# A change to a kernel

A Trainium2 kernel in Tile. Each change is traced through the code before it is run; then its result is given, and at the end why.

## The inputs

From the reference program:

~~~python
D_MODEL = 1024
BATCH = 1
SEQ = 512
DEPTH = 2
MIX_WIDTH = 2 * D_MODEL
HEAD_DIM = 64
BLOCK = 128
SWA_HEADS = (MIX_WIDTH // 4) // HEAD_DIM
SWA_KV_HEADS = SWA_HEADS // 4
SWA_WINDOW = 128
FOX_HEADS = (MIX_WIDTH // 4) // HEAD_DIM
SSM_HEAD_DIM = 64
SSM_HEADS = (MIX_WIDTH // 2) // SSM_HEAD_DIM
SSM_GROUPS = 2
SSM_STATE = 128
SSM_CONV = 4
SSM_CHUNK = 128
MEM_TOKENS = 256
MEM_HEADS = 4
MEM_HEAD_DIM = D_MODEL // MEM_HEADS
ROPE_THETA = 10000.0
EPS = 1e-6
NEG_INF = -1e30
SWA_W = SWA_HEADS * HEAD_DIM
SWA_KV_W = SWA_KV_HEADS * HEAD_DIM
FOX_W = FOX_HEADS * HEAD_DIM
SSM_W = SSM_HEADS * SSM_HEAD_DIM
SSM_BC_W = SSM_GROUPS * SSM_STATE
SSM_CONV_W = SSM_W + 2 * SSM_BC_W
IN_SPLITS = (SWA_W, SWA_KV_W, SWA_KV_W, SWA_W,
             FOX_W, FOX_W, FOX_W, FOX_HEADS, FOX_W,
             SSM_W, SSM_CONV_W, SSM_HEADS)
IN_W = SWA_W + 2 * SWA_KV_W + SWA_W + 4 * FOX_W + FOX_HEADS + SSM_W + SSM_CONV_W + SSM_HEADS
GRID_W = 64
CTX_LEN = 256
NA_HEADS = 6
def setup_inputs(seed=0):
    out = dict(first_inputs(seed))
    for name, value in second_inputs(seed + 1).items():
        if name != "x":
            out[name + "_2"] = value
    return out
def setup_inputs(seed=0):
    import zlib
    import numpy as np
    out = dict(_drawn_inputs(seed))
    spreads = {}
    factors = {'swa_sinks': 8.0,
     'ssm_norm_w': 2.934,
     'norm_xq_w': 8.0,
     'norm_mem_w': 8.0,
     'ctx_2': 2.879,
     'na_q_norm_2': 8.0,
     'na_k_norm_2': 8.0,
     'na_rpb_2': 6.704,
     'hg_norm_2': 2.961}
    for name, (base, spread) in spreads.items():
        noise = np.random.default_rng([zlib.crc32(name.encode()), seed]).standard_normal(out[name].shape)
        drawn = base * np.exp(spread * noise) if base else spread * noise
        out[name] = jnp.asarray(drawn.astype(out[name].dtype))
    for name, factor in factors.items():
        out[name] = (out[name] * factor).astype(out[name].dtype)
    return out
~~~

## The kernel

This version passes the check below. Parts that the changes do not touch are left out, as marked.

~~~python
import math
from contextlib import ExitStack, contextmanager
import numpy as np
import concourse.bass as bass
import concourse.tile as tile
from concourse import mybir
F32 = mybir.dt.float32
F32R = mybir.dt.float32r
BF = mybir.dt.bfloat16
I32 = mybir.dt.int32
U32 = mybir.dt.uint32
U8 = mybir.dt.uint8
AF = mybir.ActivationFunctionType
OP = mybir.AluOpType
AX = mybir.AxisListType
PSUM = bass.MemoryType.PSUM
P = 128
D = 1024
T = 512
KT = D // P
DEPTH = 2
NEG = -1.0e30
BIG = 1.0e37
EPS = 1e-6
O_QA, O_KA, O_VA, O_GA = 0, 512, 640, 768
O_QB, O_KB, O_VB, O_FB, O_GB = 1280, 1792, 2304, 2816, 2824
O_Z, O_XBC, O_DT = 3336, 4360, 5896
PAIR = [h for j in range(4) for h in (j, 4 + j)]
def _pieces(w, nf=1):
    k, n = w.shape
    c = nf * P
    return np.ascontiguousarray(w.reshape(k // P, P, n // c, c).transpose(2, 1, 0, 3).reshape(n // c, P, -1))
def _cols(v):
    return np.ascontiguousarray(v.reshape(-1, P).T)
def _bc(v):
    return np.ascontiguousarray(np.broadcast_to(v.reshape(1, -1), (P, v.size)))
def _heads(base, order, hd=64):
    return np.concatenate([np.arange(base + h * hd, base + (h + 1) * hd) for h in order])
def _const1():
    i = np.arange(P)
    f = np.float32
    pos = np.arange(T, dtype=f)
    inv = (1.0 / (f(10000.0) ** (np.arange(0, 64, 2, dtype=f) / f(64)))).astype(f)
    ang = (pos[:, None] * inv[None, :]).astype(f)
    cos = np.cos(ang.astype(np.float64)).astype(f).T
    sin = np.sin(ang.astype(np.float64)).astype(f).T
    c = {}
    c["up"] = (i[:, None] <= i[None, :]).astype(f)
    c["ls"] = (i[:, None] > i[None, :]).astype(f)
    prev = np.where(i[None, :] > i[:, None], 0, NEG).astype(f)
    cur = np.where(i[None, :] <= i[:, None], 0, NEG).astype(f)
    b = {"band0": np.concatenate([np.full_like(cur, NEG), cur, prev, cur], 1),
         "band": np.concatenate([prev, cur, prev, cur], 1), "caus": cur, "idb": np.eye(P, dtype=f)}
    c["causT"] = np.where(i[None, :] >= i[:, None], 0, NEG).astype(f)
    c["sgn"] = np.tile(np.concatenate([-np.ones(8), np.ones(16)]).astype(f)[None], (P, 1))
    sel = np.zeros((P, 24), f)
# ... lines 57 to 60 left out
    rope = np.concatenate([np.tile(cos, (4, 1)), np.tile(np.concatenate([-sin, sin], 0), (2, 1))], 1)
    return c, b, np.ascontiguousarray(rope)
def _pack(c):
    off, o = {}, 0
    for k, v in c.items():
        off[k] = (o, v.shape[1])
        o += v.shape[1]
    return np.ascontiguousarray(np.concatenate(list(c.values()), 1)), off
def _layout(inp):
    g = {k: np.asarray(v) for k, v in inp.items()}
    A = {}
    A["x"] = g["x"][0]
    A["mem"] = g["mem"][0]
    c, b, rope = _const1()
    A["constb"], boff = _pack(b)
    A["rope1"] = rope
    xbc = O_XBC
    ftiles = np.concatenate([
        np.arange(O_VA, O_VA + 128), np.arange(O_VB, O_VB + 512),
        np.arange(O_KA, O_KA + 128), _heads(O_QA, PAIR), _heads(O_GA, PAIR),
        np.arange(O_KB, O_KB + 512), np.arange(O_QB, O_QB + 512), np.arange(O_GB, O_GB + 512),
        np.arange(xbc + 1024, xbc + 1536), np.arange(xbc, xbc + 1024), np.arange(O_Z, O_Z + 1024),
    ])
    ncols = np.concatenate([np.arange(O_FB, O_FB + 8), np.arange(O_DT, O_DT + 16)])
    vec, vec2, c2 = {}, {}, {}
    _layout2(g, A, vec2, c2)
    c2["id"] = np.eye(P, dtype=np.float32)
    A["const1"], coff = _pack(c)
    A["const2"], coff2 = _pack(c2)
    for l in range(DEPTH):
        w = g["w_in"][l]
        A[f"w_f{l}"] = _pieces(w[:, ftiles])
        w24 = np.concatenate([w[:, ncols], np.zeros((D, 8), w.dtype)], 1)
        A[f"w_s{l}"] = np.ascontiguousarray(w24.reshape(KT, P, 32).transpose(1, 0, 2).reshape(P, -1))
        wo = g["w_out"][l]
        wo = np.concatenate([wo[_heads(0, PAIR)], wo[512:]], 0)
        for n, (r0, r1, nf) in enumerate(((0, 512, 2), (512, 1024, 2), (1024, 2048, 1))):
            A[f"w_o{l}{n}"] = _pieces(wo[r0:r1], nf)
        for m in ("mq", "mk", "mv", "mo"):
            A[f"w_{m}{l}"] = _pieces(g["w_" + m][l])
        vec[f"nmix{l}"] = _cols(g["norm_mix_w"][l])
        vec[f"nxq{l}"] = _cols(g["norm_xq_w"][l])
        vec[f"nmem{l}"] = _cols(g["norm_mem_w"][l])
        vec[f"nssm{l}"] = _cols(g["ssm_norm_w"][l])
        vec[f"b24{l}"] = _bc(np.concatenate([g["b_forget"][l], g["dt_bias"][l]]))
        vec[f"sink{l}"] = _bc(g["swa_sinks"][l][PAIR])
        vec[f"alog{l}"] = _bc(g["a_log"][l])
        cw = np.concatenate([g["conv_w"][l], g["conv_b"][l][None]], 0)
        cw = np.concatenate([cw[:, 1024:], cw[:, :1024]], 1)
        vec[f"conv{l}"] = np.ascontiguousarray(cw.reshape(5, 12, P).transpose(2, 1, 0).reshape(P, 60))
        vec[f"dsk{l}"] = np.ascontiguousarray(np.repeat(g["d_skip"][l], 64).reshape(8, P).T)
    vec["fnw"] = vec2["fnw2"] = _cols(g["final_norm_w"])
    A["vec1"], voff = _pack(vec)
# ... lines 114 to 118 left out
NACOL = np.arange(64)
NA_WS = np.clip(NACOL - 8, 0, 48)
NA_KS = [0, 8, 24, 32]
LV = (1, 2, 4, 8, 16)
NAORD = np.concatenate([np.arange(16), np.arange(32, 48), np.arange(16, 32), np.arange(48, 64)])
def _const2():
    f = np.float32
    i = np.arange(P)
    t = np.arange(T)
    inv = (f(10000.0) ** (-np.arange(16, dtype=f) / f(16))).astype(f)
    ar = ((t // 64).astype(f)[:, None] * inv).astype(f).astype(np.float64)
    ac = ((t % 64).astype(f)[:, None] * inv).astype(f).astype(np.float64)
    cos = np.concatenate([np.cos(ar), np.cos(ac)] * 4, 1).astype(f).T
    sin = np.concatenate([-np.sin(ar), -np.sin(ac), np.sin(ar), np.sin(ac)] * 2, 1).astype(f).T
    mask = np.zeros((P, 4, 32, 8), f)
    for j in range(4):
# ... lines 135 to 137 left out
        mask[:, j] = np.where(np.repeat(ok, 8, 0)[:, :, None], 0, NEG)
    d = {"ind2": (i[:, None] // 64 == np.arange(2)[None]).astype(f)}
    s, u = np.arange(P)[:, None] % 32, np.arange(32)[None]
    ms = []
    for m in LV:
        ms.append((s // (2 * m) == u // (2 * m)) & ((s % (2 * m) < m) != (u % (2 * m) < m)))
    d["id32"] = (s == u).astype(f)
    c = {"cos2": np.ascontiguousarray(cos), "sin2": np.ascontiguousarray(sin), "namask": mask.reshape(P, 1024),
         "hmask": np.ascontiguousarray(np.concatenate(ms, 1).astype(f))}
    return c, d
def _rpb(r):
    ci, ri = np.arange(P) // 8, np.arange(P) % 8
    u, rk = np.arange(48), np.arange(8)
    dr = rk[None, None, :] - ri[:, None, None] + 7
    dc = np.clip(u[None, :, None] - 16 - ci[:, None, None] + 15, 0, 30)
    return np.ascontiguousarray(r[:, dr, dc].transpose(1, 0, 2, 3).reshape(P, 6 * 384))
def _layout2(g, A, vec, cst):
    cp, d = _const2()
    cst.update(d)
    A.update(cp)
    A["ctx_in"] = g["ctx_2"][0]
    vec["cc"] = np.ascontiguousarray(
        np.stack([_cols(g["c_2"][0]), _cols(g["c_ctx_2"])], 2).reshape(P, 16))
    lb = g["hg_lb_logits_2"]
    vec["lbl"] = np.concatenate([_cols(lb[d_, l]) for l in range(2) for d_ in range(2)], 1)
    for l in range(DEPTH):
        w = g["w_in_2"][l]
        fc = [np.arange(768, 1152)]
        fc += [_heads(o, range(6)).reshape(6, 64)[:, NAORD].reshape(-1) for o in (384, 0)]
        fc += [np.arange(o + ft * P, o + ft * P + P) for ft in range(3) for o in (1152, 1536, 1920, 2688)]
        fc += [np.arange(2304, 2688), np.arange(3584, 3840), np.arange(3328, 3584), np.arange(3072, 3328)]
        A[f"v_f{l}"] = _pieces(w[:, np.concatenate(fc)])
        A[f"v_o{l}0"] = _pieces(g["w_out_2"][l][:384], 2)
        A[f"v_o{l}1"] = _pieces(g["w_out_2"][l][768:], 2)
        A[f"v_o{l}2"] = _pieces(g["w_out_2"][l][384:768], 2)
        A[f"wm{l}"] = np.ascontiguousarray(
            g["w_mod_2"][l].reshape(8, P, 3, 4, 2, 256).transpose(2, 4, 0, 1, 3, 5).reshape(48, P, 1024))
        A[f"rpb{l}"] = _rpb(g["na_rpb_2"][l])
        wr = np.concatenate([g["w_router_2"][l], np.zeros((D, 16), w.dtype)], 1)
        A[f"wr{l}"] = np.ascontiguousarray(wr.reshape(KT, P, 32).transpose(1, 0, 2).reshape(P, -1))
        for nm, key in (("eg", "w_exp_gate_2"), ("eu", "w_exp_up_2")):
            A[f"{nm}{l}"] = np.ascontiguousarray(
                g[key][l].reshape(16, 2, 4, P, 512).transpose(0, 1, 3, 2, 4).reshape(32, P, 2048))
        A[f"ed{l}"] = np.ascontiguousarray(
            g["w_exp_down_2"][l].reshape(16, 4, P, 2, 512).transpose(0, 3, 2, 1, 4).reshape(32, P, 2048))
        vec[f"bm{l}"] = _cols(g["b_mod_2"][l])
        vec[f"n1{l}"] = _cols(g["norm1_w_2"][l])
        vec[f"n2{l}"] = _cols(g["norm2_w_2"][l])
        for nm, key in (("q", "na_q_norm_2"), ("k", "na_k_norm_2")):
            vec[f"w{nm}{l}"] = np.ascontiguousarray(np.tile(g[key][l][NAORD], 2)[:, None])
        vec[f"hgn{l}"] = np.ascontiguousarray(np.tile(g["hg_norm_2"][l], 2)[:, None])
        vec[f"cw2{l}"] = np.ascontiguousarray(
            g["conv_w_2"][l].reshape(3, 2, P).transpose(2, 1, 0).reshape(P, 6))
EW = 11
FILL_NA = (0, 1) * 6
FILL_H = (1, (0, 1, 0, 1, 0, 1, 0), 1, 0)
def feat(x):
    return [x[:, k] for k in range(KT)]
class _K:
    def __init__(self, ctx, tc, A, off, boff):
        self.tc, self.nc, self.A = tc, tc.nc, A
        self.n = self.ns = 0
        self.off, self.boff = off, boff
        self.packs = {}
        self.queue, self.early, self.post = [], [], []
        self.side, self.due = iter(()), 0
        e = ctx.enter_context
        self.pools = {"one": e(tc.tile_pool(name="p_one", bufs=1)),
                      "y": e(tc.tile_pool(name="p_y", bufs=8, reuse_waits="tile"))}
        self.ps = e(tc.tile_pool(name="ps", bufs=1, space=PSUM))
        self.ps_bufs = {"g": 2, "s": 2, "t": 2, "o": 1, "a": 1}
    @contextmanager
    def scope(self, **bufs):
        self.ns += 1
        with ExitStack() as st:
            for nm, n in bufs.items():
                self.pools[nm] = st.enter_context(self.tc.tile_pool(name=f"p{self.ns}_{nm}", bufs=n, reuse_waits="tile"))
            yield
        for nm in bufs:
            del self.pools[nm]
    def nm(self, base="t"):
        self.n += 1
        return f"{base}_{self.n}"
    def tl(self, tag, shape, dt=F32):
        return self.pools[tag].tile(shape, dt, name=self.nm(tag), tag=tag)
    def one(self, name, shape, dt=F32):
        return self.pools["one"].tile(shape, dt, name=name, tag=name)
    def sm(self, name, shape, dt=F32):
        return self.pools["sm"].tile(shape, dt, name=self.nm(name), tag=name)
    def s1(self, name, shape, dt=F32):
        return self.pools["s1"].tile(shape, dt, name=self.nm(name), tag=name)
    def pt(self, tag, shape=None, dt=F32):
        return self.ps.tile(shape or [P, 512], dt, name=self.nm("ps" + tag), tag=tag, bufs=self.ps_bufs[tag])
    def pack(self, pool, *names):
        for n in names:
            t = self.pools[pool].tile([P, self.A[n].shape[1]], F32, name=n + "_sb", tag=n)
            self.nc.sync.dma_start(t, self.A[n])
            self.packs[n] = t
    def c(self, k):
        n, o, w = self.off[k]
        return self.packs[n][:, o:o + w]
    v = c
    def consts(self):
        nc = self.nc
        self.pack("one", "const2", "vec2")
        self.idf = self.c("id")
        self.onesf = self.one("onesf", [P, P])
        nc.vector.memset(self.onesf, 1.0)
    def consts1(self):
        self.pack("s1", "const1", "vec1")
        w = self.A["constb"].shape[1]
        cb = self.s1("cstb", [P, w], BF)
        self.nc.gpsimd.dma_start(cb, self.A["constb"])
        self.band0b, self.bandb, self.causb, self.idb, selb = (cb[:, o:o + n] for o, n in self.boff.values())
        self.selb = selb[:72]
    def rsqrt(self, ss, n, scale, out=None):
        a = self.s1("rq_a", [P, 36])[:, :n]
        self.nc.vector.tensor_scalar(a, ss, scale, EPS, OP.mult, OP.add)
        return self.newton(a, n, out)
# ... lines 257 to 272 left out
        vec, act = self.nc.vector, self.nc.scalar
# ... lines 274 to 291 left out
    def to_feat(self, src, nt, dst, tag, ss=None):
# ... lines 293 to 308 left out
    def sums(self, x, nt, w=None, tag="ac"):
        acc = None
        wait = None
        def push(k=None):
            nonlocal acc, wait
            if k is None and tag == "ac":
                return acc, wait
            if wait is not None and wait is not acc:
                self.nc.vector.tensor_tensor(acc, acc, wait, OP.add)
            if k is None:
                return (acc,)
            sq = self.tl(tag if acc is None else "t", [P, 512])[:, :nt * P]
            acc = sq if acc is None else acc
            self.nc.scalar.activation(sq, x[k], AF.Square, scale=1.0 if w is None else w[:, k:k + 1])
            wait = sq
        return push
    def all_sums(self, x, nt, tag="ac"):
        push = self.sums(x, nt, None, tag)
        for k in range(KT):
            push(k)
        return push()
    def over_features(self, pq, *sums):
        cols = [[c[:, i:i + P] for c in s] for s in sums for i in range(0, s[0].shape[-1], P)]
        mm = [(n, c[j]) for j in range(2) for n, c in enumerate(cols) if j < len(c)]
        for i, (n, c) in enumerate(mm):
            self.nc.tensor.matmul(pq[:, n:n + 1], c, self.onesf[:, :1], start=i == 0, stop=i == len(mm) - 1)
        return len(cols)
    def fold(self, *sums):
        pq = self.pt("t")
        n = self.over_features(pq, *sums)
        return self.rsqrt(pq[:, :n], n, 1.0 / D)
    def row_of(self, rs, nt, tag="t"):
        pb = self.pt("t")[:, :nt * P]
        for i in range(nt):
            self.nc.tensor.transpose(pb[:, i * P:(i + 1) * P], rs[:, i:i + 1].to_broadcast([P, P]), self.idf)
        rb = self.tl(tag, [P, 512])[:, :nt * P]
        self.nc.scalar.activation(rb, pb, AF.Copy)
        return rb
    def pair(self, tag, w):
        if w <= 256:
            hl = self.tl(tag, [P, 2, 256], F32R)
            return hl[:, 0, :w], hl[:, 1, :w]
        return self.tl(tag, [P, 512], F32R)[:, :w], self.tl(tag, [P, 512], F32R)[:, :w]
    def norm(self, x, nt, wcol, bcol=None, tag="h", keep=None, rb=None, ps=None):
        out = []
        for _ in self.norm_steps(out, x, nt, wcol, bcol, tag, keep, rb, ps):
            pass
        return out
    def norm_steps(self, out, x, nt, wcol, bcol=None, tag="h", keep=None, rb=None, ps=None):
# ... lines 358 to 376 left out
    def load(self, src):
        nc = self.nc
        w = src.shape[-1]
        raw = self.tl("wr", [P, 1024])[:, :w]
        nc.sync.dma_start(raw, src)
        hi = self.tl("wh", [P, 1024], F32R)[:, :w]
        nc.scalar.activation(hi, raw, AF.Copy)
        lo = self.tl("wl", [P, 1024], F32R)[:, :w]
        nc.vector.tensor_tensor(lo, raw, hi, OP.subtract)
        return hi, lo
    def ahead(self, src, *tiles):
        self.early += [self.load(src[p]) for p in tiles]
    def mm3(self, ps, a, b, first, last):
        t = self.nc.tensor
        t.matmul(ps, a[0], b[0], start=first, stop=False)
        t.matmul(ps, a[0], b[1], start=False, stop=False)
        t.matmul(ps, a[1], b[0], start=False, stop=last)
    def gemm(self, *args):
        for _ in self.steps(*args):
            pass
    def later(self, *args):
        g = self.steps(*args)
        self.queue.append(g)
        return g
    def fill(self, n=1):
        while n and self.queue:
            if next(self.queue[0], None) is None:
                self.queue.pop(0)
            else:
                n -= 1
    def aside(self):
        self.due += 1
        if self.due % 2 == 0:
            for _ in range(2):
                next(self.side, None)
    def until(self, g):
        while g in self.queue:
            self.fill()
        self.settle()
    def steps(self, src, tiles, sets, cb, nf=1, first=0):
        kk = len(sets[0])
        tiles = list(tiles)
# ... lines 419 to 442 left out
    def gate(self, ps, out):
        t = self.tl("tg", [P, 512])[:, :ps.shape[-1]]
        self.nc.scalar.activation(t, ps, AF.Tanh, scale=0.5)
        self.nc.vector.scalar_tensor_tensor(out, t, 1.0, ps, OP.add, OP.mult)
    def hilo(self, src, tag):
        hi, lo = self.pair(tag, src.shape[-1])
        self.nc.scalar.activation(hi, src, AF.Copy)
        self.nc.vector.tensor_tensor(lo, src, hi, OP.subtract)
        return hi, lo
    def stacked(self, src, double):
        act, vec, pool = self.nc.scalar, self.nc.vector, self.nc.gpsimd
# ... lines 454 to 468 left out
    def scores(self, ps, q, k, last):
        self.nc.tensor.matmul(ps, q, k[0], start=False, stop=False)
        self.nc.tensor.matmul(ps, q, k[1], start=False, stop=last)
    def settle(self):
        while self.post:
            self.post.pop(0)()
    def tokens_later(self, *args):
        self.post.append(lambda: self.tokens(*args))
    def tokens(self, src, nt, dst):
        pp = self.pt("t")[:, :nt * P]
        for i in range(nt):
            self.nc.tensor.transpose(pp[:, i * P:(i + 1) * P], src[:, i * P:(i + 1) * P], self.idf)
        self.nc.scalar.activation(dst, pp.rearrange("p (i d) -> p i d", i=nt), AF.Copy)
    def add_to(self, x, *sums):
        def cb(f, s, ps):
            self.nc.vector.tensor_tensor(x[:, f], x[:, f], ps, OP.add)
            for push in sums:
                push(f)
        return cb
    def small_weights(self, l):
        raw = self.tl("tg", [P, 512])[:, :256]
        self.nc.sync.dma_start(raw, self.A[f"w_s{l}"])
        return raw
    def mixer1(self, l, x, ps, rb):
        nc = self.nc
        A = self.A
        ten, vec, act, pool = nc.tensor, nc.vector, nc.scalar, nc.gpsimd
# ... lines 496 to 499 left out
        V = []
        def cb_v(f, s, ps):
            t = self.tl("tg", [P, 512])
            act.activation(t, ps, AF.Copy)
            o = self.tl("f2", [P, 4, P])
            self.tokens_later(t, 4, o)
            V.append(o)
# ... lines 507 to 511 left out
        def cb_rope(f, s, ps):
            sw = self.tl("tg", [P, 512])
            for b in range(4):
                act.activation(sw[b * 32:(b + 1) * 32], ps[(b ^ 1) * 32:(b ^ 1) * 32 + 32], AF.Copy)
            o = self.tl("t", [P, 512])
            vec.tensor_tensor(o, ps, rope, OP.mult)
            pool.tensor_tensor(sw, sw, rops, OP.mult)
            vec.tensor_tensor(o, o, sw, OP.add)
            qk.append(self.stacked(o, not qk))
        def cb_gate(lst):
            def cb(f, s, ps):
                o = self.tl("f2", [P, 512])
                self.gate(ps, o)
                lst.append(o)
            return cb
# ... lines 527 to 582 left out
        va, vb = V[0], V[1:]
# ... lines 584 to 629 left out
        def cb_keep(f, s, ps):
            kq.append(self.stacked(ps, f < 18))
# ... lines 632 to 755 left out
        def cb_y(f, s, ps):
            t = self.tl("tg", [P, 512])
            vec.tensor_tensor(t, ps, rb, OP.mult)
            pool.tensor_tensor(x[:, f], x[:, f], t, OP.add)
            push(f)
# ... lines 761 to 765 left out
        nc, A = self.nc, self.A
        vec, act = nc.vector, nc.scalar
# ... lines 768 to 781 left out
        ten, vec, act = self.nc.tensor, self.nc.vector, self.nc.scalar
# ... lines 783 to 793 left out
    def memory_kv(self, l, mT, between):
        A = self.A
        act = self.nc.scalar
        kT, vm = [], []
        def cbk(f, s, ps):
            kT.append(self.hilo(ps, "f2"))
        def cbv(f, s, ps):
            if f % 2 == 0:
                vm.append(self.tl("f2", [P, 2, 2, P]))
            t = self.tl("tg", [P, 512])[:, :256]
            act.activation(t, ps, AF.Copy)
            self.tokens_later(t, 2, vm[-1][:, f % 2])
# ... lines 806 to 810 left out
    def memory1(self, l, x, mT, ps, cx):
        nc = self.nc
        A = self.A
        ten, vec, act = nc.tensor, nc.vector, nc.scalar
# ... lines 815 to 817 left out
        def cbq(f, s, ps):
            qT.append(self.hilo(ps, "f2"))
        yT = []
        for h in range(4):
# ... lines 822 to 824 left out
            for i in range(4):
# ... lines 826 to 831 left out
                for kt in range(2):
                    ten.transpose(pp[:, kt * P:(kt + 1) * P], p_[:, kt * P:(kt + 1) * P], self.idf)
                for kt in range(2):
                    act.activation(pT[kt][:, i * P:(i + 1) * P], pp[:, kt * P:(kt + 1) * P], AF.Copy)
# ... lines 836 to 849 left out
    def final_norm(self, ps):
        nc = self.nc
        pq = self.pt("t")[:, :8]
        self.over_features(pq, *ps)
        rr = self.one("rfin", [P, 2, 4])
        a = self.s1("rq_a", [P, 36])[:, :8]
        m = self.s1("rq_m", [P, 8])
        nc.vector.tensor_scalar(m, pq, 1.0 / D, None, OP.mult)
        nc.vector.tensor_scalar(a[:, :4], m[:, :4], EPS, None, OP.add)
        nc.vector.scalar_tensor_tensor(a[:, 4:], a[:, :4], EPS, m[:, 4:], OP.mult, OP.add)
        self.newton(a, 8, rr.rearrange("p v i -> p (v i)"))
        return rr
    def softmax_rows(self, ss, n, scale):
        vec = self.nc.vector
        w = len(ss)
        m = self.sm("mx", [P, 2])
        for a, s_ in enumerate(ss):
            vec.tensor_reduce(m[:, a:a + 1], s_, AX.X, OP.max)
        nmx = self.sm("nmx", [P, 2])
        vec.tensor_scalar(nmx[:, :w], m[:, :w], -scale, None, OP.mult)
# ... lines 870 to 878 left out
    def weigh(self, po, ps, blocks):
        ten = self.nc.tensor
        for b0 in range(0, len(blocks), 2):
            bl = blocks[b0:b0 + 2]
            pp = self.pt("t")
            for i, (c, _) in enumerate(bl):
                for a in range(2):
                    ten.transpose(pp[:, (2 * i + a) * P:(2 * i + a + 1) * P], ps[a][:, c:c + P], self.idf)
            pT = self.tl("t", [P, 512])
            w = 2 * len(bl) * P
            self.nc.scalar.activation(pT[:, :w], pp[:, :w], AF.Copy)
            for i, (_, v) in enumerate(bl):
                for a in range(2):
                    ten.matmul(po[a * 64:a * 64 + 64], v[:, a * 64:a * 64 + 64],
                               pT[:, (2 * i + a) * P:(2 * i + a + 1) * P],
                               start=b0 + i == 0, stop=b0 + i == len(blocks) - 1)
    def consts2(self):
        nc, A = self.nc, self.A
        self.hm = self.one("hm", [P, 5 * 32], U8)
        hm = self.tl("t", [P, 512])[:, :5 * 32]
        nc.sync.dma_start(hm, A["hmask"])
        nc.vector.tensor_copy(self.hm, hm)
        cc = self.v("cc").rearrange("p (k v) -> p k v", v=2)
        th = self.sm("cth", [P, 8, 2])
        nc.scalar.activation(th, cc, AF.Tanh, scale=0.5)
        hc = self.sm("chf", [P, 8, 2])
        nc.vector.tensor_scalar(hc, cc, 0.5, None, OP.mult)
        self.cs = self.one("cs", [P, 8, 32])
        nc.vector.memset(self.cs, 0.0)
        nc.vector.scalar_tensor_tensor(self.cs[:, :, :2], th, 1.0, hc, OP.add, OP.mult)
        lbl = self.v("lbl")
        self.lb = self.one("lb", [P, 2, 6])
        nc.vector.tensor_tensor(self.lb[:, 0], lbl[:, :6], lbl[:, 6:], OP.subtract)
        nc.vector.tensor_tensor(self.lb[:, 1], lbl[:, 6:], lbl[:, :6], OP.subtract)
        nc.scalar.activation(self.lb, self.lb, AF.Exp)
        nc.vector.tensor_scalar(self.lb, self.lb, BIG, 1.0, OP.min, OP.add)
        nc.vector.reciprocal(self.lb, self.lb)
        self.mod = [self.one(f"mod{l}", [P, 6, 8, 2]) for l in range(DEPTH)]
    def adaln(self, l):
        nc = self.nc
        bm = self.v(f"bm{l}")
        for s in range(3):
            ps = self.pt("a")
            for n in range(16):
                hf, k = n // 8, n % 8
                raw = self.tl("wm", [P, 1024])
                nc.sync.dma_start(raw, self.A[f"wm{l}"][s * 16 + n])
                for j in range(4):
                    nc.tensor.matmul(ps[32 * j:32 * j + 32, hf * 256:hf * 256 + 256], self.cs[:, k],
# ... lines 928 to 930 left out
            nc.scalar.activation(row, ps, AF.Copy)
            pq = self.pt("a")
            for b in range(4):
                nc.tensor.transpose(pq[:, b * P:(b + 1) * P], row[:, b * P:(b + 1) * P], self.idf)
            nc.vector.tensor_tensor(
                self.mod[l][:, 2 * s:2 * s + 2].rearrange("p m (h b) v -> p (m h) b v", h=2),
                pq.rearrange("p (b j r) -> p j b r", b=4, j=4)[:, :, :, :2],
                bm[:, 16 * s:16 * s + 16].rearrange("p (j b) -> p j b", j=4)[:, :, :, None].to_broadcast([P, 4, 4, 2]),
                OP.add)
    def mod_cols(self, l, v, n, w):
        a = self.sm("mA", [P, 8])
        b = self.sm("mB", [P, 8])
        m = self.mod[l]
        self.nc.vector.scalar_tensor_tensor(a, m[:, n + 1, :, v], 1.0, w, OP.add, OP.mult)
        self.nc.vector.tensor_copy(b, m[:, n, :, v])
        return a, b
    def add_gated(self, l, n, x, cx, *sums):
        def cb(f, s, ps):
            dst = (x if s == 0 else cx)[:, f]
            self.nc.vector.scalar_tensor_tensor(dst, ps, self.mod[l][:, n, f, s:s + 1], dst, OP.mult, OP.add)
            if sums:
                sums[s](f)
        return cb
    def mixer2(self, l, x, cx, need, rows, prev):
        nc, A = self.nc, self.A
        ten, vec, act, pool = nc.tensor, nc.vector, nc.scalar, nc.gpsimd
# ... lines 957 to 964 left out
        else:
# ... lines 966 to 970 left out
            hT = self.norm(x, 4, a_, b_, rb=self.row_of(rows[:, 1], 4))
        both = [hT, hcT]
        mine = both if need else [hT]
        seg = [slice(0, 512), slice(512, 768)]
        bycol = lambda a: a.rearrange("p (c r) -> p r c", r=8)
        byrow = lambda a: a.rearrange("p (r c) -> p r c", r=8)
        V = []
# ... lines 978 to 1013 left out
            def cb(f, s, ps, f0=f0, raws=raws, pss=pss, ns=len(sets)):
                if s == 0:
                    raws.append(self.tl("e3", [P, 768]))
                n = 4 if s == 0 else 2
                act.activation(raws[-1][:, seg[s]], ps, AF.Copy)
                sq = self.tl("tg", [P, 512])[:, :n * P]
                act.activation(sq, raws[-1][:, seg[s]], AF.Square)
                for i in range(n):
                    c = (f - f0) * 12 + s * 8 + 2 * i
                    ten.matmul(pss[:, c:c + 2], sq[:, i * P:(i + 1) * P], self.c("ind2"),
                               start=f == f0 and s == 0 and i == 0, stop=f == f0 + 2 and s == ns - 1 and i == n - 1)
# ... lines 1025 to 1054 left out
        def cbi(f, s, ps):
            if s == 0:
                I.append(self.tl("v", [P, 9, P]))
            n = 4 if s == 0 else 2
            t = self.tl("tg", [P, 512])[:, :n * P]
            act.activation(t, ps, AF.Copy)
            self.tokens_later(t, n, I[-1][:, 4 * s:4 * s + n])
        def hgrn_in(ft):
            self.hgrn_in(ft, vf, both, mine, got)
            return self.later(vf, [21 + ft], both, cbi)
        ready = [hgrn_in(0)]
        mix = []
        for hp in range(3):
            po = self.pt("o")
            G = self.tl("n", [P, 2, 384])
# ... lines 1070 to 1118 left out
        W = 768 if need else 512
# ... lines 1120 to 1122 left out
        def cbu(f, s, ps):
            if s == 0:
                uu[f - 24] = self.tl("e3", [P, 768])
            act.activation(uu[f - 24][:, seg[s]], ps, AF.Copy)
        def cbc(f, s, ps):
            k = f - 26
            w = ps.shape[-1]
            if s == 0:
                yy[k] = self.tl("e3", [P, 768])
            z = self.tl("xc", [P, 514])
            pool.memset(z[:, 0:w + 2:w + 1], 0.0)
            vec.tensor_tensor(z[:, 1:w + 1], ps, uu[k][:, seg[s]], OP.mult)
            d = yy[k][:, seg[s]]
            vec.tensor_scalar(d, z[:, 0:w], cw[:, k, 0:1], None, OP.mult)
            for j in (1, 2):
                vec.scalar_tensor_tensor(d, z[:, j:j + w], cw[:, k, j:j + 1], d, OP.mult, OP.add)
        def cbb(f, s, ps):
            d = yy[f - 28][:, seg[s]]
            vec.tensor_tensor(d, ps, d, OP.mult)
        def out_part(n, parts, *sums):
            sets = [[self.hilo(o[:, :512], "h") for o in parts]]
            if need:
                sets.append([self.hilo(o[:, 512:], "y") for o in parts])
            self.gemm(A[f"v_o{l}{n}"], range(4), sets, self.add_gated(l, 2, x, cx, *sums), 2)
# ... lines 1147 to 1163 left out
        return [p() for p in push]
    def hgrn_in(self, ft, vf, both, mine, out):
        act = self.nc.scalar
        got = {}
# ... lines 1168 to 1186 left out
    def hgrn(self, l, ft, got, I, need, om):
        nc = self.nc
        ten, vec, act, pool = nc.tensor, nc.vector, nc.scalar, nc.gpsimd
        W = 768
        SW = 768 if need else 512
        ntl = SW // P
        q, K = got[0], got[1]
        F = self.tl("z2", [P, 2, 768])
        Q = self.tl("z2", [P, 2, 768])
# ... lines 1196 to 1217 left out
        S = self.tl("n", [P, 768])[:, :64 * ntl].rearrange("p (a i t) -> p a i t", a=2, t=32)
# ... lines 1219 to 1221 left out
        def view(t, off, *dims):
            a = t[:]
            return bass.AP(tensor=a.tensor, offset=a.offset + off, ap=[list(a.ap[0])] + [list(d) for d in dims])
        def level(n, lhs, rhs):
            ps = [self.pt("s")[:, :ntl * n].rearrange("p (i t) -> p i t", t=n) for _ in range(2)]
            for i in range(ntl):
                for a in range(2):
                    for g in range(P // n):
                        t0 = i * P + g * n
                        ten.matmul(ps[a][g * n:(g + 1) * n, i], lhs(a, g, t0), rhs(a, g, t0), start=True, stop=True)
            return ps
        def merge(m):
            k_, q_ = view(K, 0, *dims(m, W)), view(Q, 0, *dims(m, SW))
            vec.tensor_tensor(k_, k_, view(F, m, (2 * m, W // (2 * m)), (768 - m, 2), (0, m)), OP.mult)
            vec.tensor_tensor(q_, q_, view(F, 768 + m, (2 * m, SW // (2 * m)), (-768 - m, 2), (0, m)), OP.mult)
            fd = ((768, 2), (2 * m, W // (2 * m)))
            vec.tensor_tensor(view(F, 0, *fd), view(F, 0, *fd), view(F, m, *fd), OP.mult)
# ... lines 1239 to 1287 left out
        for i0, i1 in ((0, 4), (4, 6)):
            if i0 >= ntl:
                continue
            po = self.pt("o")
            mm = []
            for i in range(i0, i1):
                for a in range(2):
                    mm.append((a, i, I[:, i, half(a)], Sb[:, a, i]))
# ... lines 1296 to 1298 left out
            for n, (a, i, x, y) in enumerate(mm):
                ten.matmul(po[half(a), (i - i0) * P:(i - i0 + 1) * P], x, y, start=n < 2, stop=n >= len(mm) - 2)
            act.activation(osum[:, i0 * P:i1 * P], po[:, :(i1 - i0) * P], AF.Copy)
        sq = self.tl("f3", [P, 768])
        act.activation(sq[:, :SW], osum[:, :SW], AF.Square)
# ... lines 1304 to 1312 left out
        gate = got[3]
        for i0, i1 in ((0, 4), (4, 6)):
            if i0 >= ntl:
                continue
            pb = self.pt("t")
            w = (i1 - i0) * P
            for i in range(i0, i1):
                ten.transpose(pb[:, (i - i0) * P:(i - i0 + 1) * P], rx[:, i], self.idf)
            o2 = osum[:, i0 * P:i1 * P]
            vec.scalar_tensor_tensor(o2, gate[:, i0 * P:i1 * P], 0.5, o2, OP.mult, OP.mult)
            vec.scalar_tensor_tensor(o2, o2, self.v(f"hgn{l}"), pb[:, :w], OP.mult, OP.mult)
        om.append(osum)
    def router(self, l, v, x, nt, tag):
        ten, vec = self.nc.tensor, self.nc.vector
        a2, b2 = self.mod_cols(l, v, 3, self.v(f"n2{l}"))
        y = self.tl("y", [P, 512])
        wr = y[:, :256].rearrange("p (k e) -> p k e", k=8)
        self.nc.sync.dma_start(y[:, :256], self.A[f"wr{l}"])
        pb = self.pt("t")[:, :16]
        for k in range(KT):
# ... lines 1333 to 1338 left out
        def push(k=None):
            if k is not None:
                squares(k)
                wait.append(k)
            if k is None or len(wait) == 6:
                for j in wait[:4]:
                    ten.matmul(pl[32 * (j % 4):32 * (j % 4) + 32], wr[:, j], x[:, j], start=j < 4, stop=j >= 4)
                del wait[:4]
            return None if k is not None else (squares(), pl, y)
        return push
    def route(self, l, v, x, nt, cap, state, got):
        nc = self.nc
        ten, vec, act = nc.tensor, nc.vector, nc.scalar
        W = nt * P
        sums, pl, wr = state
        lb = wr[:, 256:272]
        rs = self.fold(sums)
        lt = self.tl("t", [P, 512])[:, :W]
        act.activation(lt, pl, AF.Copy)
        yield
        pp = self.pt("t")[:, :W]
        for i in range(nt):
            ten.transpose(pp[:, i * P:(i + 1) * P], lt[:, i * P:(i + 1) * P], self.idf)
        lg = self.s1(f"lg{v}", [P, 4, 16])[:, :nt]
        vec.tensor_reduce(lg, pp.rearrange("p (i g e) -> p i e g", i=nt, g=4)[:, :, :16], AX.X, OP.add)
        vec.tensor_tensor(lg, lg, rs[:, :, None].to_broadcast([P, nt, 16]), OP.mult)
        vec.tensor_tensor(lg, lg, lb[:, None, :].to_broadcast([P, nt, 16]), OP.add)
        yield
        m = self.sm(f"rm{v}", [P, 4])[:, :nt]
        vec.tensor_reduce(m, lg, AX.X, OP.max)
        aff = self.s1(f"aff{v}", [P, 4, 16])[:, :nt]
        vec.tensor_tensor(aff, lg, m[:, :, None].to_broadcast([P, nt, 16]), OP.subtract)
        act.activation(aff, aff, AF.Exp)
        vec.tensor_reduce(m, aff, AX.X, OP.add)
        vec.reciprocal(m, m)
        vec.tensor_tensor(aff, aff, m[:, :, None].to_broadcast([P, nt, 16]), OP.mult)
        pa = self.pt("t")
        for i in range(nt):
            ten.transpose(pa[:16, i * P:(i + 1) * P], aff[:, i], self.idf)
        wk = self.tl("y", [16, 512])[:, :W]
        yield
        for i in range(nt):
            raw, row = self.tl("in", [P, D]), self.tl("row", [P, D])
            for s in range(2):
                pq = self.pt("s")
                for k in range(4):
                    ten.transpose(pq[:, k * P:(k + 1) * P], x[:, 4 * s + k, i * P:(i + 1) * P], self.idf)
                act.activation(row[:, s * 512:(s + 1) * 512], pq, AF.Copy, scale=rs[:, i:i + 1])
                act.activation(raw[:, s * 512:(s + 1) * 512], pq, AF.Copy)
            nc.gpsimd.dma_start(self.normed[v][i * P:(i + 1) * P, :], row)
            nc.gpsimd.dma_start(self.acc[v][i * P:(i + 1) * P, :], raw)
        val = self.s1(f"val{v}", [16, cap])
        idx = self.s1(f"idx{v}", [16, cap], U32)
        for n in range(cap // 8):
            c = slice(8 * n, 8 * n + 8)
            left = wk if n else pa[:16, :W]
            vec.max(val[:, c], left)
            vec.max_index(idx[:, c], val[:, c], left)
            if n < cap // 8 - 1:
                vec.match_replace(wk, val[:, c], left, -1.0)
        yield
        fi = self.s1(f"fi{v}", [16, cap])
        vec.tensor_copy(fi, idx)
        ne = P // cap
        ng = 16 // ne
        pg = self.pt("t")
        one = self.idf[:16]
        for r in range(ne):
            o = pg[r * cap:(r + 1) * cap]
            ten.matmul(o[:, :ng], fi, one[:, r:16:ne], start=True, stop=False)
            ten.matmul(o[:, 8:16], val, one[:, r % 2:16:2], start=False, stop=r > 0)
            if r == 0:
                ten.matmul(o[:, 16:32], fi, one[:, :16], start=False, stop=True)
        gi = self.s1(f"gi{v}", [P, ng], U32)
        vec.tensor_copy(gi, pg[:, :ng])
        si = self.s1(f"si{v}", [cap, 16], U32)
        vec.tensor_copy(si, pg[:cap, 16:32])
        vw = self.s1(f"vw{v}", [P, 8])
        vec.tensor_copy(vw, pg[:, 8:16])
        yield
        gate = self.s1(f"gate{v}", [P, D])
        for s in range(2):
            pq = self.pt("t")
            for k in range(4):
                ten.transpose(pq[:, k * P:(k + 1) * P],
                              self.mod[l][:, 5, 4 * s + k, v:v + 1].to_broadcast([P, P]), self.idf)
            act.activation(gate[:, s * 512:(s + 1) * 512], pq, AF.Copy)
        got[v] = gi, si, vw, gate
    def ffn(self, l, x, cx, need, states):
        nc, A = self.nc, self.A
        ten, vec, act = nc.tensor, nc.vector, nc.scalar
        acts = [("gu", 0)] + [a for q in range(1, 8) for a in (("gu", q), ("d", q - 1))] + [("d", 7)]
        pieces = []
        for what, q in acts:
            ee = (2 * q, 2 * q + 1)
            if what == "gu":
                pieces += [A[f"{n}{l}"][2 * e + j] for j in range(2) for n in ("eg", "eu") for e in ee]
            else:
                pieces += [A[f"ed{l}"][2 * e + j] for j in range(2) for e in ee]
        spare = [x[:, :4], x[:, 4:], cx.rearrange("p (k h) c -> p k (h c)", h=2)]
        loaded = []
        def fetch():
            n = len(loaded) % (EW + len(spare))
            raw = self.tl("ew", [P, 4, 512]) if n < EW else spare[n - EW]
            nc.sync.dma_start(raw, pieces[len(loaded)].rearrange("p (k c) -> p k c", k=4))
            loaded.append(raw)
        nxt = [0]
        def eload():
            if nxt[0] == len(loaded):
                fetch()
            nxt[0] += 1
            return loaded[nxt[0] - 1]
        for _ in range(EW):
            fetch()
        streams = [(0, x, 4, 64)] + ([(1, cx, 2, 32)] if need else [])
        got = {}
        run = [self.route(l, v, xs, nt, cap, states[v], got) for v, xs, nt, cap in streams]
        for _ in range(6):
            for r in run:
                next(r, None)
        self.experts(l, acts, got, eload)
        if need:
            self.reload(x, cx)
    def gather(self, v, gi, n):
        row = self.tl("in", [P, D])
        self.nc.gpsimd.indirect_dma_start(row[:], None, self.normed[v][:, :],
                                          bass.IndirectOffsetOnAxis(ap=gi[:, n:n + 1], axis=0))
        return row
    def modulated(self, v, row):
        nc = self.nc
        o = self.tl("xg", [P, KT, P])
        a2, b2 = self.mods[v]
        for s in range(2):
            pq = self.pt("t")
            for k in range(4):
                nc.tensor.transpose(pq[:, k * P:(k + 1) * P], row[:, (4 * s + k) * P:(4 * s + k + 1) * P], self.idf)
            for k in range(4):
                d = 4 * s + k
                nc.scalar.activation(o[:, d], pq[:, k * P:(k + 1) * P], AF.Identity, scale=a2[:, d:d + 1], bias=b2[:, d:d + 1])
        return o
    def experts(self, l, acts, got, eload):
        nc = self.nc
        ten, vec, act, pool = nc.tensor, nc.vector, nc.scalar, nc.gpsimd
        self.mods = {v: self.mod_cols(l, v, 3, self.v(f"n2{l}")) for v in got}
        two = 1 in got
        rows, xg, hid = {}, {}, {}
        def fetch(q):
            for v in range(1 + (two and q % 2 == 0)):
                if q < 8:
                    rows[v, q] = self.gather(v, got[v][0], q // 2 if v else q)
        def inputs(q):
            for v in range(1 + (two and q % 2 == 0)):
                if q < 8:
                    xg[v, q] = xg[v, q + v] = self.modulated(v, rows.pop((v, q)))
        def hidden(q, v, g, u, n):
# ... lines 1494 to 1502 left out
            for f in range(4):
                ten.transpose(pp[:, f, :n], th[:, f * P:(f + 1) * P], self.idf[:n, :n])
            h = self.tl(f"hid{v}", [P, 4, n])
            act.activation(h, pp[:, :, :n], AF.Copy)
            hid[v, q] = h
        def gate_up(q):
            pg, pu = self.pt("g"), self.pt("g")
            pv = self.pt("o") if two else None
            x0 = xg[0, q]
            for j in range(2):
                w = [[eload() for _ in range(2)] for _ in range(2)]
                if two:
                    for k in range(4):
                        d = 4 * j + k
# ... lines 1517 to 1522 left out
                    if j:
                        hidden(q, 1, pv[:64], pv[64:], 64)
                for ps, wn in ((pg, w[0]), (pu, w[1])):
                    for k in range(4):
                        d = 4 * j + k
                        for e in range(2):
                            ten.matmul(ps[e * 64:(e + 1) * 64], x0[:, d, e * 64:(e + 1) * 64], wn[e][:, k],
                                       start=d == 0, stop=d == 7)
            hidden(q, 0, pg, pu, P)
        def down(q):
            w = [[eload() for _ in range(2)] for _ in range(2)]
            if two:
                gi, si, val, gate = got[1]
                ps = self.pt("a")
# ... lines 1537 to 1562 left out
        for what, q in acts:
# ... lines 1564 to 1567 left out
            else:
                down(q)
    def scatter(self, v, y, si, q, n):
        for e in range(2):
            self.nc.gpsimd.indirect_dma_start(
                self.acc[v][:, :], bass.IndirectOffsetOnAxis(ap=si[:, 2 * q + e:2 * q + e + 1], axis=0),
                y[e * n:(e + 1) * n, :], None, compute_op=OP.add)
# ... lines 1575 to 1577 left out
        for v, xs, nt, c0 in ((1, cx, 2, 0), (0, x, 4, 2)):
# ... lines 1579 to 1591 left out
    def block2(self, x, cx, rb, dram, out):
        self.rs2 = self.one("rs2", [P, 6])
        for l in range(DEPTH):
            need = l < DEPTH - 1
            with self.scope(v=3, z2=4, n=1, e3=5, sb=1, f3=9, h=16, t=5, tg=2, xc=1, wr=2, wh=2, wl=2, sm=2, s1=1):
                states = self.mixer2(l, x, cx, need, *rb)
            self.normed = [dram.tile([n, D], F32, name=f"normed{l}{n}", tag=f"n{n}") for n in ((T, 256) if need else (T,))]
            self.acc = [dram.tile([n, D], F32, name=f"acc{l}{n}", tag=f"a{n}") for n in (T, 256)] if need else [out]
            with self.scope(ew=EW, row=4, **{"in": 4}, xg=4, hid0=2, **({"hid1": 2} if need else {}), t=5, sm=2, s1=1):
                self.ffn(l, x, cx, need, states)
            rb = None, self.rs2
def tile_body(ctx, tc, A, off, boff, out):
    nc = tc.nc
    K = _K(ctx, tc, A, off, boff)
    dram = ctx.enter_context(tc.tile_pool(name="p_dram", bufs=1, space=bass.MemoryType.DRAM))
# ... lines 1607 to 1627 left out
def kernel(**inputs):
# ... lines 1629 to 1633 left out
    for name, a in layout.items():
        a = np.ascontiguousarray(a)
        arrays[f"in_{name}_dram"] = a
        aps[name] = nc.dram_tensor(f"in_{name}_dram", a.shape, mybir.dt.from_np(a.dtype), kind="ExternalInput").ap()
    out = nc.dram_tensor("out_0_dram", (T, D), F32, kind="ExternalOutput").ap()
# ... lines 1639 to 1644 left out
~~~

## The check

Each version is built for the chip and then run in the instruction-level simulator with its race detector on. The run must end, and the outputs must be finite and agree with the reference within bounds. A version can fail by a data race, a semaphore race, a deadlock, NaN or inf, wrong values, a read of memory that it has not written, or a refusal by the build. The simulator fills memory that was never written with NaN and refuses most reads of bytes that still belong to an earlier tile. Tile gives a tile its slot at its first write; tiles of one tag take their slots in the order in which the code first writes them, while other ready work may be reordered; a deadlock over slots is found when the kernel is built.

## Change 1, to the kernel above

~~~diff
--- before.py
+++ after.py
@@ -85,6 +85,7 @@
     vec, vec2, c2 = {}, {}, {}
     _layout2(g, A, vec2, c2)
     c2["id"] = np.eye(P, dtype=np.float32)
+    A["flip"] = np.ascontiguousarray(np.kron(np.eye(2), np.eye(64)[::-1]).astype(np.float32))
     A["const1"], coff = _pack(c)
     A["const2"], coff2 = _pack(c2)
     for l in range(DEPTH):
@@ -1366,16 +1367,19 @@
         yield
         m = self.sm(f"rm{v}", [P, 4])[:, :nt]
         vec.tensor_reduce(m, lg, AX.X, OP.max)
-        aff = self.s1(f"aff{v}", [P, 4, 16])[:, :nt]
+        wide = self.s1(f"aff{v}", [P, 4, 32])[:, :nt]
+        vec.memset(wide, 0.0)
+        aff = wide[:, :, :16]
         vec.tensor_tensor(aff, lg, m[:, :, None].to_broadcast([P, nt, 16]), OP.subtract)
         act.activation(aff, aff, AF.Exp)
         vec.tensor_reduce(m, aff, AX.X, OP.add)
         vec.reciprocal(m, m)
         vec.tensor_tensor(aff, aff, m[:, :, None].to_broadcast([P, nt, 16]), OP.mult)
-        pa = self.pt("t")
+        if v == 0:
+            self.pa = self.pt("t")[:, :256]
         for i in range(nt):
-            ten.transpose(pa[:16, i * P:(i + 1) * P], aff[:, i], self.idf)
-        wk = self.tl("y", [16, 512])[:, :W]
+            g = 32 * (2 if v else i // 2)
+            ten.matmul(self.pa[g:g + 32, (i % 2) * P:(i % 2 + 1) * P], wide[:, i], self.idf, start=True, stop=True)
         yield
         for i in range(nt):
             raw, row = self.tl("in", [P, D]), self.tl("row", [P, D])
@@ -1387,34 +1391,70 @@
                 act.activation(raw[:, s * 512:(s + 1) * 512], pq, AF.Copy)
             nc.gpsimd.dma_start(self.normed[v][i * P:(i + 1) * P, :], row)
             nc.gpsimd.dma_start(self.acc[v][i * P:(i + 1) * P, :], raw)
-        val = self.s1(f"val{v}", [16, cap])
-        idx = self.s1(f"idx{v}", [16, cap], U32)
-        for n in range(cap // 8):
-            c = slice(8 * n, 8 * n + 8)
-            left = wk if n else pa[:16, :W]
-            vec.max(val[:, c], left)
-            vec.max_index(idx[:, c], val[:, c], left)
-            if n < cap // 8 - 1:
-                vec.match_replace(wk, val[:, c], left, -1.0)
+        if v == 0:
+            self.misc = self.tl("y", [P, 512])
+            nc.scalar.dma_start(self.misc[:, 256:384], self.A["flip"])
+            val = self.misc[:96, 192:256]
+            idx = self.s1("idx", [96, 64], U32)
+            wk = self.tl("y", [96, 512])[:, :256]
+            self.top = self.misc[:96, 128:192], val
+            for n in range(8):
+                r = slice(0, 96 if n < 4 and self.two else 64)
+                c = slice(8 * n, 8 * n + 8)
+                left = (wk if n else self.pa)[r]
+                vec.max(val[r, c], left)
+                vec.max_index(idx[r, c], val[r, c], left)
+                if n < 7:
+                    vec.match_replace(wk[r], val[r, c], left, -1.0)
         yield
-        fi = self.s1(f"fi{v}", [16, cap])
-        vec.tensor_copy(fi, idx)
+        fi, val = self.top
+        if v == 0:
+            vec.tensor_copy(fi[:64], idx[:64])
+            vec.tensor_scalar(fi[32:64], fi[32:64], 256.0, None, OP.add)
+            if self.two:
+                vec.tensor_copy(fi[64:, :32], idx[64:, :32])
         ne = P // cap
         ng = 16 // ne
-        pg = self.pt("t")
-        one = self.idf[:16]
-        for r in range(ne):
-            o = pg[r * cap:(r + 1) * cap]
-            ten.matmul(o[:, :ng], fi, one[:, r:16:ne], start=True, stop=False)
-            ten.matmul(o[:, 8:16], val, one[:, r % 2:16:2], start=False, stop=r > 0)
-            if r == 0:
-                ten.matmul(o[:, 16:32], fi, one[:, :16], start=False, stop=True)
+        pgs = [self.pt("t")] + ([] if v else [self.pt("o")])
+        pg = pgs[0]
+        for h in range(1 if v else 2):
+            p0 = 64 if v else 32 * h
+            f_, v_ = (a[p0:p0 + 16, :cap] for a in (fi, val))
+            one = self.idf[p0:p0 + 16]
+            for r in range(ne):
+                o = pgs[h][r * cap:(r + 1) * cap]
+                ten.matmul(o[:, :ng], f_, one[:, p0 + r:p0 + 16:ne], start=True, stop=False)
+                ten.matmul(o[:, 8:16], v_, one[:, p0 + r % 2:p0 + 16:2], start=False, stop=r > 0)
+                if r == 0:
+                    ten.matmul(o[:, 16:32], f_, one[:, p0:p0 + 16], start=False, stop=bool(v))
+                    if v == 0:
+                        ten.matmul(o[:, 32:48], v_, one[:, p0:p0 + 16], start=False, stop=True)
         gi = self.s1(f"gi{v}", [P, ng], U32)
-        vec.tensor_copy(gi, pg[:, :ng])
         si = self.s1(f"si{v}", [cap, 16], U32)
-        vec.tensor_copy(si, pg[:cap, 16:32])
         vw = self.s1(f"vw{v}", [P, 8])
-        vec.tensor_copy(vw, pg[:, 8:16])
+        if v:
+            vec.tensor_copy(gi, pg[:, :ng])
+            vec.tensor_copy(si, pg[:cap, 16:32])
+            vec.tensor_copy(vw, pg[:, 8:16])
+        else:
+            both, first, flip = self.misc[:, :112], self.misc[:, 112:128], self.misc[:, 256:384]
+            vec.tensor_copy(both[:, :16], pg[:, :16])
+            vec.tensor_copy(both[:, 64:80], pgs[1][:, :16])
+            vec.tensor_copy(both[:64, 16:48], pg[:64, 16:48])
+            vec.tensor_copy(both[:64, 80:112], pgs[1][:64, 16:48])
+            pq = self.pt("t")
+            ten.matmul(pq[:, :16], flip, both[:, 64:80], start=True, stop=True)
+            ten.matmul(pq[:64, 16:48], flip[:64, :64], both[:64, 80:112], start=True, stop=True)
+            for n, i0, v0, w, out in ((P, 0, 8, 8, gi), (64, 16, 32, 16, si)):
+                a, b = (t[:n, i0:i0 + w] for t in (both, pq))
+                va, vb = (t[:n, v0:v0 + w] for t in (both, pq))
+                f = first[:n, :w]
+                vec.tensor_tensor(f, va, vb, OP.is_ge)
+                if n == P:
+                    vec.tensor_tensor(vw, va, vb, OP.max)
+                vec.tensor_tensor(a, a, b, OP.subtract)
+                vec.tensor_tensor(a, a, f, OP.mult)
+                vec.tensor_tensor(out, a, b, OP.add)
         yield
         gate = self.s1(f"gate{v}", [P, D])
         for s in range(2):
@@ -1451,6 +1491,7 @@
         for _ in range(EW):
             fetch()
         streams = [(0, x, 4, 64)] + ([(1, cx, 2, 32)] if need else [])
+        self.two = need
         got = {}
         run = [self.route(l, v, xs, nt, cap, states[v], got) for v, xs, nt, cap in streams]
         for _ in range(6):
~~~

### Trace

1. Hunks in order.
- `_layout`: new DRAM array `A["flip"]`, [128,128], two reversed 64-row identities.
- Stage 3 of `route`: `aff` becomes columns 0:16 of a zeroed `wide` [P,nt,32]. One PSUM tile `self.pa` (tag "t", 256 columns) serves both streams, and matmuls replace the transposes.
- Stage 4: `misc` and `wk` of tag "y" and `idx` [96,64], with eight rounds of max on stream 0 only.
- Stage 5: `fi` and `val` are views of `misc`. Stream 0 has two PSUM tiles (tags "t" and "o"), then a flip matmul and a select.
- `ffn`: `self.two = need`.

2. Is `flip` available under that name? `_layout` puts it in `A`, and `kernel` makes an input for each entry of `layout.items()`. The return lines of `_layout` are left out. `np.kron(np.eye(2), np.eye(64)[::-1])` is 128 by 128 and symmetric, so using it as lhsT needs no transpose. The DMA fills `misc[:, 256:384]`, 128 columns.

3. Stage 3 shapes. `wide[:, i]` is [128,32] and the identity [128,128], so each output is [32,128].
- Stream 0: i=0,1 give g=0, columns 0:128 and 128:256. i=2,3 give g=32, same columns.
- Stream 1: i=0,1 give g=64.

Partitions 0:96 are thus whole when `two`, and 0:64 otherwise. Rows 16:32, 48:64 and 80:96 come from the memset columns and are zero, not NaN. The memset precedes the subtract that writes `aff`, and both are accesses of one tile.

4. Does a second `start=True` in the same quadrant destroy the first 128 columns? The Trainium skill's PSUM page says that `first_mm` clears bits and not data. Nothing accumulates here, so the columns survive. All these matmuls have K=128, one row tile, so no two row tiles meet in that bank.

5. Is `self.pa` alive long enough, and filled by stream 1 before it is read? `ffn` calls `next(r, None)` for stream 0, then stream 1, six times. Call 3 of stream 0 makes `pa`; call 3 of stream 1 writes partitions 64:96; call 4 of stream 0 reads. Between them no `pt("t")` is called: stage 4 uses `pt("s")`. The next "t" tiles are `pg` of stream 0, `pq`, then `pg` of stream 1. With two slots, `pq` reuses `pa`'s slot once the round-0 readers end, and they depend on nothing later. No slot cycle follows.

6. The rounds. With `two`, n=0: r=0:96, left=`pa`, `val[0:96,0:8]`, and `match_replace` writes `wk[0:96]` whole, 256 columns. n=3: r=0:96, and values 24:32 complete 32 for stream 1. n=4: r=0:64. n=7: columns 56:64, no replace. Without `two`, r=0:64 throughout, so `pa[64:96]` is never read.

Zero rows have ties: 64 of 256 zeros are taken. The values and indices of those rows enter no matmul, since the slices are `p0:p0+16`.

7. Unwritten bytes in `idx`: rows 64:96 are written in columns 0:32 only, and `idx[64:, :32]` is the only read there. Rows 0:64 are written in columns 0:64. `fi` follows the same bounds, and +256 goes to partitions 32:64 only, which are tokens 256 to 511. Stream 1 uses `[:16, :cap]` from p0=64 with cap=32, exactly the written part.

8. Overlaps in `misc`: `both` 0:112, `first` 112:128, `fi` 128:192, `val` 192:256, `flip` 256:384. Disjoint. In `both`, columns 48:64 and the upper partitions of 16:48 and 80:112 are never written. The reads are 0:16 and 64:80 on 128 partitions, and 16:48 and 80:112 on 64. They match.

9. Extraction matmuls. Half h=1 takes lhsT and rhs both at partition 32, K=16, a legal row-tile start. Its output is the "o" bank, while h=0 writes the "t" bank. Could different row tiles meet in one bank? The skill's PSUM page names that as a collision, and `pgs[h]` closes it. Stream 1 at row 64 writes its own `pg`, given only after the earlier tile of that slot is released.

Bits: r=0 starts columns 0:8 with `start=True`, clearing quadrants 0 and 1, so 8:16, 16:32 and 32:48 overwrite. r=1 does so for quadrants 2 and 3. The last matmul of r=0 has stop set for v=0 (columns 32:48) and for v=1 (`bool(v)`).

10. The `pq` matmuls: first K=128, M=128 into columns 0:16, then K=64, M=64 into partitions 0:64, columns 16:48. Is that two row tiles in one bank? The second lies on rows 0:63, which the first also occupies, so these are not the disjoint row tiles of one tiling mode for which the collision was measured. Matmuls start and complete in program order. The Trainium skill does not say more on mixed sizes, so a small doubt stays. The second start again clears bits only.

11. Is the merge right? Both lists descend. Partition m holds A[m], and the flip gives B[63-m]. Taking the larger of each pair yields the top 64 of the union. For `gi`, columns 0:8 are indices and 8:16 values, in `both` and in `pq`; for `si`, 16:32 and 32:48. The select `(a-b)*f+b` is exact on integers below 512. `gi`, `vw` and `si` make the same choice from the same values, so gather and scatter rows agree; the order within an expert changes nothing in the sum.

12. Operand rules: each `tensor_tensor` here has one PSUM input (`pq`) and one SBUF input, or both in SBUF starting at partition 0. `a` is read and written at the same addresses. U32 output from an add converts as the former copy did. DVE operands start at partitions 0, 32 or 64.

13. Slots and space. Tag "y" has 8 slots; here `misc` and `wk` are held, with the router tiles read in stages 1 and 2 only. For its slot the flip DMA on the ACT queue waits at most for earlier "y" tiles, whose readers come earlier in the code. In s1, removed `val`, `idx`, `fi` give back 1152 bytes when `two` (768 otherwise); `idx` takes 256 and `aff` grows by 256 per stream. The total shrinks.

14. Weighing. No fault was found. The riskiest access is stage 4's read of `self.pa[0:96]`, which needs stream 1's write; the loop over `run` places that write first in the code. The residual doubts are the mixed row sizes in `pq` and the unseen holders of tag "y". The forecast is that it passes.

Verdict before the run: it passes the check (chance of passing: 82 in 100).

### Result

The version passed the check.

## Why change 1 passed

A near version was refused by the build:

~~~text
ValueError: Not enough space for pool "p3_s1" with 11.65625 kb per partition, max_allocated=0 in MemoryType.SB. There was 10.875 kb per partition left
  Pool allocated at kernel.py:215
  line 1682, in kernel: with ExitStack() as ctx:
~~~

From that version to this one (the hunks that bear on the fault; one other is left out):

~~~diff
--- before.py
+++ after.py
@@ -900,6 +900,4 @@
         nc.sync.dma_start(hm, A["hmask"])
         nc.vector.tensor_copy(self.hm, hm)
-        self.flip = self.one("flip", [P, P])
-        nc.sync.dma_start(self.flip, A["flip"])
         cc = self.v("cc").rearrange("p (k v) -> p k v", v=2)
         th = self.sm("cth", [P, 8, 2])
@@ -1395,8 +1393,10 @@
             nc.gpsimd.dma_start(self.acc[v][i * P:(i + 1) * P, :], raw)
         if v == 0:
-            val = self.s1("val", [96, 64])
+            self.misc = self.tl("y", [P, 512])
+            nc.scalar.dma_start(self.misc[:, 256:384], self.A["flip"])
+            val = self.misc[:96, 192:256]
             idx = self.s1("idx", [96, 64], U32)
             wk = self.tl("y", [96, 512])[:, :256]
-            self.top = self.s1("top", [96, 64]), val
+            self.top = self.misc[:96, 128:192], val
             for n in range(8):
                 r = slice(0, 96 if n < 4 and self.two else 64)
@@ -1416,12 +1416,12 @@
         ne = P // cap
         ng = 16 // ne
-        pg = self.pt("t")
+        pgs = [self.pt("t")] + ([] if v else [self.pt("o")])
+        pg = pgs[0]
         for h in range(1 if v else 2):
             p0 = 64 if v else 32 * h
             f_, v_ = (a[p0:p0 + 16, :cap] for a in (fi, val))
             one = self.idf[p0:p0 + 16]
-            c0 = 64 * h
             for r in range(ne):
-                o = pg[r * cap:(r + 1) * cap, c0:]
+                o = pgs[h][r * cap:(r + 1) * cap]
                 ten.matmul(o[:, :ng], f_, one[:, p0 + r:p0 + 16:ne], start=True, stop=False)
                 ten.matmul(o[:, 8:16], v_, one[:, p0 + r % 2:p0 + 16:2], start=False, stop=r > 0)
@@ -1438,13 +1438,12 @@
             vec.tensor_copy(vw, pg[:, 8:16])
         else:
-            both = self.s1("both", [P, 112])
+            both, first, flip = self.misc[:, :112], self.misc[:, 112:128], self.misc[:, 256:384]
             vec.tensor_copy(both[:, :16], pg[:, :16])
-            vec.tensor_copy(both[:, 64:80], pg[:, 64:80])
+            vec.tensor_copy(both[:, 64:80], pgs[1][:, :16])
             vec.tensor_copy(both[:64, 16:48], pg[:64, 16:48])
-            vec.tensor_copy(both[:64, 80:112], pg[:64, 80:112])
+            vec.tensor_copy(both[:64, 80:112], pgs[1][:64, 16:48])
             pq = self.pt("t")
-            ten.matmul(pq[:, :16], self.flip, both[:, 64:80], start=True, stop=True)
-            ten.matmul(pq[:64, 16:48], self.flip[:64, :64], both[:64, 80:112], start=True, stop=True)
-            first = self.s1("first", [P, 16])
+            ten.matmul(pq[:, :16], flip, both[:, 64:80], start=True, stop=True)
+            ten.matmul(pq[:64, 16:48], flip[:64, :64], both[:64, 80:112], start=True, stop=True)
             for n, i0, v0, w, out in ((P, 0, 8, 8, gi), (64, 16, 32, 16, si)):
                 a, b = (t[:n, i0:i0 + w] for t in (both, pq))
~~~

The easiest place to break was space in pool `s1` of the first `ffn` scope. The near version's message gives the rule: pool `p3_s1` wanted 11.65625 KB per partition and 10.875 were left, 800 bytes short. That `p3` is this scope is likely; the message does not say.

In the differing lines the near version put `val` (256 bytes), `top` (256), `both` (448) and `first` (64) in `s1`, 1024 bytes, and `flip` (512) in pool `one`. This version gives all five columns of one tile, `self.misc = self.tl("y", [P, 512])`. Pool `y` is already held with 8 slots, and [P, 512] tiles are already used there, so it need not grow. The 1536 bytes saved exceed the 800 missing by 736, apart from rounding and from the hunk that is left out.

Inside `misc` the columns stay apart: `both` 0:112, `first` 112:128, `fi` 128:192, `val` 192:256, `flip` 256:384.

The near version also put both halves of the merge in one PSUM tile from row starts 0 and 32. The build refused it before any run, so no run here shows what that would do. `pgs[h]` puts the halves in separate tiles, so the two row starts no longer share a bank.

The trace in hindsight. The forecast was right. Step 13 decided the space: giving back 1152 bytes against 256 for `idx` and 512 for the two `aff` tiles is 384 bytes less in `s1`. It did not name space in `s1` as the main risk; step 14 named the read of `self.pa[0:96]`, which the order of the loop over `run` does close.

Step 6 is false in "64 of 256 zeros are taken" for rows 80:96: they run only while `n < 4`, so 32 are taken there; 64 holds for rows 16:32 and 48:64.

The pass settles, at the build, the doubt about unseen holders of tag "y" and, for the simulator, the doubt about mixed row sizes in `pq`. The chip stays open. Step 2 rested partly on the left-out return of `_layout`.

To carry over. When a change adds small tiles to a nearly full pool, add their bytes against those it removes, in every pool alive in that scope; columns of a tile whose slot is already paid for cost no new space if their ranges stay disjoint.
